# A change to a kernel

A Trainium2 kernel in raw Bass. Each change is traced through the code before it is run; then its result is given, and at the end why.

## The inputs

From the reference program:

~~~python
D_MODEL = 1024
BATCH = 1
SEQ = 512
DEPTH = 2
HEAD_DIM = 64
N_HEADS = 16
DIL_WINDOWS = (128, 512, 2048)
DIL_RATES = (1, 4, 16)
N_DIL = 3
N_KV_HEADS = 2
CMP_STRIDE = 16
CMP_LEN = 32
CMP_HIDDEN = 128
SEL_BLOCK = 64
N_SELECT = 16
SLIDE_WINDOW = 512
D_FF = 2816
Q_BLOCK = 128
ROPE_THETA = 10000.0
EPS = 1e-6
DEPTH_2 = 1
D_MIX = D_MODEL
D_LRU = D_MIX // 2
D_CONV = D_MIX - D_LRU
LRU_HEADS = 8
LRU_HEAD_DIM = D_LRU // LRU_HEADS
LRU_CONV_WIDTH = 4
LRU_C = 8.0
LRU_A_MIN = 0.9
LRU_A_MAX = 0.999
CONV_GROUPS = 8
CONV_GROUP_DIM = D_CONV // CONV_GROUPS
CONF_KERNEL = 31
PEER_HEADS = 8
PEER_N_KEYS = 128
PEER_N_EXPERTS = PEER_N_KEYS ** 2
PEER_D_QUERY = 256
PEER_HALF = PEER_D_QUERY // 2
PEER_TOPK = 16
PEER_BLOCK = 128
_drawn_inputs = setup_inputs
def setup_inputs(seed=0):
    out = dict(first_inputs(seed))
    for name, value in second_inputs(seed + 1).items():
        if name != "x":
            out[name + "_2"] = value
    return out
def setup_inputs(seed=0):
    import zlib
    import numpy as np
    out = dict(_drawn_inputs(seed))
    spreads = {}
    factors = {'a_q_gain': 6.881,
     'a_k_gain': 7.149,
     'kv_norm_g': 4.644,
     'kv_k_gain': 8.0,
     'b_q_gain': 8.0,
     'lru_b_rg_2': 36.591,
     'lru_b_ig_2': 7.661,
     'conf_norm_g_2': 13.964,
     'conf_norm_b_2': 15.289,
     'beta_lru_2': 17.473,
     'beta_conv_2': 18.682,
     'ffn_norm_g_2': 15.642,
     'final_norm_g_2': 8.694,
     'mix_norm_g_2': 2.744}
    for name, (base, spread) in spreads.items():
        noise = np.random.default_rng([zlib.crc32(name.encode()), seed]).standard_normal(out[name].shape)
        drawn = base * np.exp(spread * noise) if base else spread * noise
        out[name] = __import__('jax').numpy.asarray(drawn.astype(out[name].dtype))
    for name, factor in factors.items():
        out[name] = (out[name] * factor).astype(out[name].dtype)
    return out
~~~

## The kernel

This version passes the check below. Parts that the changes do not touch are left out, as marked.

~~~python
import concourse.bass as bass
import numpy as np
from concourse import mybir
from contextlib import ExitStack
F32 = mybir.dt.float32
F32R = mybir.dt.float32r
BF16 = mybir.dt.bfloat16
U32 = mybir.dt.uint32
ALU = mybir.AluOpType
ACT = mybir.ActivationFunctionType
AX = mybir.AxisListType
P = 128
# ... lines 13 to 18 left out
NH = 16
# ... lines 20 to 63 left out
def split_hi(k, i, c):
# ... lines 65 to 68 left out
    k.nc.scalar.activation(k.whi[:, c % 2, :], k.raw[:, c % 2, :], ACT.Copy).then_inc(k.hi_in, 1)
# ... lines 70 to 93 left out
class Ada:
# ... lines 95 to 124 left out
        at = bass.ds(16 * i + 8 * (half + self.base), KT)
# ... lines 126 to 128 left out
    def gains(self, groups):
        k, ve = self.k, self.k.nc.vector
        ve.wait_ge(self.s["read"], groups)
        for g in range(self.base, self.base + groups):
# ... lines 133 to 138 left out
            sub, kind = divmod(g - 11 * l, 3)
# ... lines 140 to 145 left out
def stage_init(k, d):
    nc = k.nc
    with ExitStack() as ctx:
# ... lines 149 to 163 left out
        def _(gp):
            ada.load_c(gp, d)
            for m in range(2 * KT):
                ada.load(gp, d, 0, m)
# ... lines 168 to 295 left out
def stage_ffn(k, name, norm, gate, d=None, ada_base=None):
# ... lines 297 to 301 left out
    with ExitStack() as ctx:
# ... lines 303 to 321 left out
        if ada:
            @blk.gpsimd
            def _(gp):
                ada.load_c(gp, d)
                with gp.Fori(0, 3) as i:
                    for m in range(2 * KT):
                        ada.load(gp, d, i, m)
        @blk.scalar
        def _(act):
            def up(i, c, it):
# ... lines 332 to 335 left out
                nc.scalar.activation(hh[:, bass.ds(2 * i + c, 1), :], sil[:, c % 2:c % 2 + 1, :],
                                     ACT.Copy).then_inc(hid_hi, 1)
# ... lines 338 to 443 left out
def stage_project_dilated(k, d, hf, norm, qkT, vt, mask):
    nc = k.nc
    f = FIRST["qkv"] + 18 * hf
    with ExitStack() as ctx:
# ... lines 448 to 473 left out
        def _(gp):
            gp.wait_ge(s["freed"], 16)
            for i in range(NB):
                gp.dma_start(k.v_dram[i].rearrange("r m n -> m r n"), vt[32 * i:32 * i + 32, 0, :, :]).then_inc(k.v_in, 16)
            gp.wait_ge(k.v_in, 80 * hf + 64)
            gp.dma_start(vt[:, 0, :, :], k.v_dram.rearrange("i r m n -> (r m) i n")).then_inc(k.v_in, 16)
            gp.wait_ge(k.v_in, 80 * hf + 80)
# ... lines 481 to 523 left out
        def _(act):
# ... lines 525 to 527 left out
            with act.Fori(0, 3) as g:
                for c in range(3):
                    split_hi(k, 3 * g, f + 2 * c + 1)
                    if c > 0:
                        for r in range(NB):
                            act.wait_ge(s["tr"], 8 * g + 4 * (c - 1) + r + 5)
                            dst = qkT[:, c - 1, bass.ds(g, 1), :, r * P:(r + 1) * P].rearrange("p a h m -> p (a h) m")
                            nc.scalar.activation(dst, heads(bank(k, 4 + r), 4), ACT.Copy).then_inc(s["trc"], 1)
# ... lines 536 to 585 left out
def stage_attend_dilated(k, d, hf, qkT, vt, mask):
    nc = k.nc
    U = 4 * NB
    with ExitStack() as ctx:
        def sb(name, shape, dt=F32):
            return scratch(k, ctx, name, shape, dt)
        W = 6 * P
        sm = sb("da_sm", [P, 3, 2, W])
# ... lines 594 to 598 left out
        s = signals(k, ctx, "da_", ("s0", "s", "max", "maxed", "neg", "exp", "w", "scaled", "tr", "copied", "pv", "pv0", "high", "o", "back"))
# ... lines 600 to 614 left out
        def _(pe):
            def scores(u):
                p, rq = divmod(u, NB)
# ... lines 618 to 631 left out
            def turn(u, h2, half):
# ... lines 633 to 637 left out
                for j in range(3):
                    at = (3 * half + j) * P
                    last = nc.tensor.transpose(bank(k, 4 + half, P, j * P), sm[:, u % 3, h2, at:at + P], k.ident[:])
# ... lines 641 to 643 left out
            def values(u):
                p, rq = divmod(u, NB)
# ... lines 646 to 681 left out
        def _(act):
            A = nc.scalar.activation
            def exps(u, h2):
                act.wait_ge(s["neg"], 2 * u + h2 + 1)
                A(sm[:, u % 3, h2, :], sm[:, u % 3, h2, :], ACT.Exp, scale=HD ** -0.5, bias=ng[:, u % 3, h2:h2 + 1],
                  accum_out=den[:, u % 3, h2:h2 + 1]).then_inc(s["exp"], 1)
            def copies(u, h2):
                p, rq = divmod(u, NB)
# ... lines 690 to 693 left out
                A(pt0[:, h2, 0:3, rq, :], k.ps[:, 4 * T:4 * T + 480].rearrange("p (i m) -> p i m", i=3)[:, :, 0:HD], ACT.Copy)\
                    .then_inc(s["copied"], 1)
                act.wait_ge(s["tr"], 2 * v + 2)
                A(pt0[:, h2, 3, rq, :], bank(k, 5, HD, HD), ACT.Copy).then_inc(s["copied"], 1)
                if u > 1:
                    act.wait_ge(s["pv"], v - 3)
                A(pt1[:, u % 2, h2, :], bank(k, 5, 2 * P, P), ACT.Copy).then_inc(s["copied"], 1)
            def high(p):
                act.wait_ge(s["pv0"], 2 * p + 2)
                A(out_hi(p), bank(k, 6 + p % 2), ACT.Copy).then_inc(s["high"], 1)
            for h2 in range(2):
                exps(0, h2)
            for u in range(U):
                for h2 in range(2):
                    if u + 1 < U:
                        exps(u + 1, h2)
                    if u % NB == 0 and u and h2 == 0:
                        high(u // NB - 1)
                    copies(u, h2)
            high(U // NB - 1)
        @blk.vector
        def _(ve):
            V = nc.vector
            def maxima(u, h2):
# ... lines 718 to 724 left out
                V.tensor_tensor_reduce(out=blocks(sm[:, u % 3, h2, 0:T]), in0=blocks(bank(k, 2 * h2)), in1=band, scale=1.0,
# ... lines 726 to 728 left out
                V.tensor_tensor_reduce(out=sm[:, u % 3, h2, T:W], in0=bank(k, 2 * h2 + 1, 2 * P),
                                       in1=mask[:, 7:9, :].rearrange("p a m -> p (a m)"), scale=1.0,
# ... lines 731 to 736 left out
            def scaled(u, h2):
# ... lines 738 to 741 left out
                V.tensor_scalar(sm[:, u % 3, h2, :], sm[:, u % 3, h2, :], w[:, u % 3, h2:h2 + 1], None, ALU.mult)\
                    .then_inc(s["scaled"], 1)
            def low(p):
                ve.wait_ge(s["high"], p + 1)
# ... lines 746 to 761 left out
def stage_out_projection(k, name, gate, permuted=False, attention=True, saved=False, lru=None):
    nc = k.nc
    f = FIRST[name]
    with ExitStack() as ctx:
# ... lines 766 to 807 left out
        def _(act):
            for kt in range(KT if attention else 0):
                act.wait_ge(s["tr"], kt + 1)
                nc.scalar.activation(k.xh[:, kt, :], bank(k, kt), ACT.Copy).then_inc(s["hi"], 1)
            for kt in range(0 if lru is None else 4):
                act.wait_ge(s["scaled"], kt + 1)
                nc.scalar.activation(k.xh[:, kt, :], lru[:, kt, :], ACT.Copy).then_inc(s["hi"], 1)
# ... lines 815 to 873 left out
def stage_shared_kv(k, d, mod):
    nc = k.nc
    f = FIRST["wkv"]
    NC = 31
    with ExitStack() as ctx:
# ... lines 879 to 958 left out
        def _(act):
            norm_high(k, act, ct, mod[1], lambda: split_hi(k, 0, f + 1))
            act.wait_ge(k.slab_used, f + 3)
            nc.scalar.activation(ct[:], k.ps[:, 4 * T:6 * T].rearrange("p (i t) -> p i t", i=2),
                                 ACT.Copy).then_inc(s["ct"], 1)
            split_hi(k, 0, f + 2)
            for c in (1, 2):
# ... lines 966 to 976 left out
                for h in range(2):
                    nc.scalar.activation(kT[:, c - 1, h, :], k.ps[0:HD, (4 + h) * T:(5 + h) * T], ACT.Copy)\
# ... lines 979 to 986 left out
            nc.scalar.activation(kcT[:], k.ps[0:HD, 6 * T:6 * T + 64].rearrange("p (h c) -> p h c", h=2)[:, :, 0:NC],
                                 ACT.Copy).then_inc(s["kc"], 1)
        @blk.vector
        def _(ve):
# ... lines 991 to 995 left out
            for i in range(2):
                for part in range(2):
                    for odd in range(2):
                        for h in range(2):
                            src = slice(HD * h, HD * h + HD)
                            last = V.tensor_tensor(win[HD * odd:HD * odd + HD, i, 8 * part:8 * part + 8, h, :],
                                                   blocks[src, i, odd::2, part:part + NC],
                                                   pos[src, i, 16 * part + odd:16 * part + 16:2].unsqueeze(2)
# ... lines 1004 to 1043 left out
def stage_project_nsa(k, d, norm, qT, gates, rs, kk, kc, vz, vcb):
    nc = k.nc
    f = FIRST["wq"]
    with ExitStack() as ctx:
# ... lines 1048 to 1055 left out
        ss = sb("nq_ss", [P, NB, NH])
# ... lines 1057 to 1082 left out
        def _(gp):
# ... lines 1084 to 1137 left out
        def _(act):
            def copies(c):
                for n in range(8 * c, 8 * c + 8):
                    r, i = divmod(n - 8 * c, 2)
                    act.wait_ge(s["tr"], n + 1)
                    nc.scalar.activation(qT[:, i, 4 * c:4 * c + 4, r * P:(r + 1) * P], heads(bank(k, 4 + n % 4), 4),
                                         ACT.Copy).then_inc(s["trc"], 1)
            norm_high(k, act, q[:, 0], norm[1], lambda: split_hi(k, 0, f + 1))
            act.wait_ge(s["const"], 48)
            nc.scalar.activation(wgh[:], wg[:], ACT.Copy).then_inc(s["wgh"], 1)
            for c in range(2):
                if c == 1:
# ... lines 1150 to 1153 left out
                    nc.scalar.activation(gates[:, :, 0:48], bank(k, 5, 4 * 64).rearrange("p (r n) -> p r n", r=NB)[:, :, 0:48],
                                         ACT.Copy).then_inc(s["gcopy"], 1)
                    copies(0)
                split_hi(k, 0, f + 2 * c + 2)
                if c == 0:
                    act.wait_ge(s["keys"], 32)
                    nc.scalar.activation(kc[0:HD, 0, :], kcp[:].rearrange("p v n -> p (v n)"), ACT.Copy)
                    nc.scalar.activation(kk[0:HD, 0, :], kT[:].rearrange("p b v t -> p (b v t)"), ACT.Copy).then_inc(s["keys_hi"], 1)
# ... lines 1162 to 1173 left out
            norm_low(k, ve, q[:, 0], norm[0], norm[1], SUM_BANK, between=lambda: split_lo(k, 0, f + 1))
            ve.wait_ge(s["wgh"], 1)
            V.tensor_tensor(wgl[:], wg[:], wgh[:].bitcast(F32), ALU.subtract).then_inc(s["wgl"], 1)
            V.tensor_tensor(tab[:, :, 0, :], rope[:, :, 0, :], gains[:].to_broadcast([P, NB, HD]), ALU.mult)
            V.tensor_tensor(tab[:, :, 1, 0:32], rope[:, :, 1, 0:32], gains[:, :, 32:64].to_broadcast([P, NB, 32]), ALU.mult)
            V.tensor_tensor(tab[:, :, 1, 32:64], rope[:, :, 1, 32:64], gains[:, :, 0:32].to_broadcast([P, NB, 32]), ALU.mult)\
                .then_inc(s["tab"], 1)
            for c in range(2):
                if c == 1:
                    split_lo(k, 0, f + 2 * c + 1)
                split_lo(k, 0, f + 2 * c + 2)
                if c == 0:
                    ve.wait_ge(s["keys_hi"], 1)
                    V.tensor_tensor(kc[0:HD, 1, :], kcp[:].rearrange("p v n -> p (v n)"), kc[0:HD, 0, :].bitcast(F32), ALU.subtract)
                    V.tensor_tensor(kk[0:HD, 1, :], kT[:].rearrange("p b v t -> p (b v t)"), kk[0:HD, 0, :].bitcast(F32),
                                    ALU.subtract).then_inc(s["keys_lo"], 1)
                    ve.wait_ge(s["tab"], 1)
                for r in range(NB):
                    n = 4 * c + r
                    raw = heads(bank(k, r))
                    ve.wait_ge(s["sq"], n + 1)
                    V.tensor_reduce(ss[:, r, 8 * c:8 * c + 8], heads(sq[:]), AX.X, ALU.add).then_inc(s["red"], 1)
                    if n:
                        ve.wait_ge(s["q"], n)
                    if c == 1:
                        ve.wait_ge(s["tr"], 2 * r + 2)
                    V.tensor_tensor(heads(q[:, r, 0, :]), raw, over_heads(gains[:, 0, :]), ALU.mult)
                    rope_mul(V, raw, heads(a[:]), heads(b[:]), tab[:, r, 0, :], tab[:, r, 1, :]).then_inc(s["mul"], 1)
                    ve.wait_ge(s["mul"], n + 1)
                    ve.sem_inc(s["freed"], 1)
                    V.tensor_tensor(q[:, r, 1, :], a[:], b[:], ALU.add).then_inc(s["q"], 1)
            ve.wait_ge(s["red"], 8)
            V.tensor_scalar(ss[:], ss[:], 1.0 / HD, EPS, ALU.mult, ALU.add).then_inc(s["var"], 1)
            ve.wait_ge(s["std"], 1)
            V.reciprocal(ss[:], rs[:]).then_inc(s["var"], 1)
            ve.wait_ge(s["var"], 2)
            V.tensor_scalar(rs[:], ss[:], HD ** -0.5, None, ALU.mult)
    k.heads += 1
def stage_attend_nsa(k, d, qT, gates, rs, kk, kc, vz, vcb):
    nc = k.nc
    NC, G, PAIRS = 32, 2 * NH, NH // 2
    with ExitStack() as ctx:
        def sb(name, shape, dt=F32):
            return scratch(k, ctx, name, shape, dt)
        qs = sb("na_q", [P, 4, 2, T], F32R)
        sm = sb("na_sm", [P, 4, 10 * P])
        smc = sb("na_smc", [P, 2, NB, 2, NC])
        ptc = sb("na_ptc", [2 * NC, 2, T])
        causal, mcmp = sb("na_causal", [P, T]), sb("na_cmp", [P, NB, NC])
        mx, ng, den = sb("na_mx", [P, 4, NB]), sb("na_ng", [P, 4, NB]), sb("na_den", [P, 4, NB])
        rd, w = sb("na_rd", [P, 2, NB]), sb("na_w", [P, 2, NB])
        mc, dc, rc, wc = (sb("na_" + n, [P, NB, 2]) for n in ("mc", "dc", "rc", "wc"))
        pt = k.h[:].rearrange("p k t -> p (k t)")
        s = signals(k, ctx, "na_", ("const", "qhi0", "qhi", "staged", "s", "maxed", "neg", "exp", "rden", "w", "scaled", "scaled3", "cshift",
                                    "tr", "copied", "pv0", "pv1", "pv2", "pvc", "cmax", "cclamp", "cneg", "cexp", "csum", "cden", "crd", "cw",
                                    "cscaled", "xh", "o"))
        blk = ctx.enter_context(nc.Block(no_gpsimd_drain=True))
        def head(g):
            return 2 * (g // 4) + g % 2, g % 4 // 2
        def span(b):
            return b * (b + 1) // 2 * P, (b + 1) * P
        def item(g, b):
            return 17 * (g // 4) + 4 * (g % 4) + b + (g % 4 > 2)
        def item_c(p):
            return 17 * p + 12
        def chunk(g, c):
            return 13 * (g // 4) + 3 * (g % 4) + c + (g % 4 > 2)
        def chunk_c(p):
            return 13 * p + 9
        CHUNKS = (((0, 0),), ((1, 0), (3, 3 * P)), ((2, 0),))
        WIDTH = (T, T, 2 * P)
        def pt_at(g, c, at, n):
            at += (g % 3) * 10 * P + c * T
            return pt[:, at:at + n]
        def queries(h):
            own, other = slice(HD * (h % 2), HD * (h % 2) + HD), slice(HD - HD * (h % 2), P - HD * (h % 2))
            return own, other, qT[own, :, h // 2, :]
        @blk.sync
        def _(sp):
            sp.dma_start(causal[:], d["mask_causal"]).then_inc(s["const"], 16)
# ... lines 1254 to 1265 stand in the diff
                h, i = head(g)
                u = item(g, b)
                if b == 0 and i == 0:
                    pe.wait_ge(s["staged"], h + 1)
                if u > 1:
                    pe.wait_ge(s["maxed"], u - 1)
                n, at = (b + 1) * P, (2 * i + h // 8) * T
                for part in range(2):
                    last = nc.tensor.matmul(bank(k, u % 2, n), qs[:, h % 4, 1, b * P:(b + 1) * P], kk[:, part, at:at + n],
                                            start=part == 0, stop=part == 1)
                last.then_inc(s["s"], 1)
            def scores_c(p):
                u = item_c(p)
                pe.wait_ge(s["staged"], 2 * p + 2)
                pe.wait_ge(s["maxed"], u - 1)
                at = p // 4 * NC
                for b in range(NB):
                    for h2 in range(2):
                        for part in range(2):
                            last = nc.tensor.matmul(bank(k, u % 2, NC, (2 * b + h2) * NC),
                                                    qs[:, (2 * p + h2) % 4, 0, b * P:(b + 1) * P], kc[:, part, at:at + NC],
                                                    start=part == 0, stop=part == 1)
                last.then_inc(s["s"], 1)
            def room(n):
                if n > 3:
                    pe.wait_ge(s["copied"], n - 3)
                return 2 + n % 4
            def turn(g, c):
                if c == 0:
                    pe.wait_ge(s["scaled"], g + 1)
                    pe.wait_ge(s["scaled3"], g + 1)
                to = room(chunk(g, c))
                for kb, at in CHUNKS[c]:
                    for b in range(kb, NB):
                        src = span(b)[0] + kb * P
                        last = nc.tensor.transpose(bank(k, to, P, at + (b - kb) * P), sm[:, g % 4, src:src + P], k.ident[:])
                last.then_inc(s["tr"], 1)
            def turn_c(p):
                pe.wait_ge(s["cscaled"], p + 1)
                to = room(chunk_c(p))
                for b in range(NB):
                    last = nc.tensor.transpose(k.ps[0:2 * NC, to * T + b * P:to * T + (b + 1) * P],
                                               smc[:, p % 2, b, :, :].rearrange("p h n -> p (h n)"), k.ident[:])
                last.then_inc(s["tr"], 1)
            def values(g, c):
                p = g // 4
                if g % 4 == 1 and c == 0 and p > 1:
                    pe.wait_ge(s["o"], p - 1)
                pe.wait_ge(s["copied"], chunk(g, c) + 1)
                for kb, at in CHUNKS[c]:
                    n = (NB - kb) * P
                    for of in (g - 1, g):
                        h, i = head(of)
                        v = HD + P * (8 * i + 2 * kb + h // 8)
                        to = (6 + p % 2) * T + kb * P
                        last = nc.tensor.matmul(k.ps[HD * (h % 2):HD * (h % 2) + HD, to:to + n], vz[:, v:v + HD],
                                                pt_at(of, c, at, n), start=i == 0 and c == 0, stop=i == 1 and c == 2)
                last.then_inc(s[("pv0", "pv1", "pv2")[c]], 1)
            def values_c(p):
                pe.wait_ge(s["copied"], chunk_c(p) + 1)
                nc.tensor.matmul(bank(k, 6 + p % 2), vcb[:, p // 4, :], ptc[:, p % 2, :], start=False, stop=False)\
                    .then_inc(s["pvc"], 1)
            for g in range(-4, G + 1):
                ahead, now, turned = g + 4 < G, 0 <= g < G, 0 <= g + 1 < G
                odd, even = now and g % 2, g > 1 and g % 2 == 0
                if ahead:
                    scores(g + 4, 0)
                if g % 4 == 3 and now:
                    values_c(g // 4)
                if even:
                    values(g - 1, 1)
                if ahead:
                    scores(g + 4, 1)
                if turned:
                    turn(g + 1, 0)
                if ahead:
                    scores(g + 4, 2)
                if odd:
                    values(g, 0)
                if even:
                    values(g - 1, 2)
                if turned:
                    turn(g + 1, 1)
                if ahead:
                    scores(g + 4, 3)
                if turned:
                    turn(g + 1, 2)
                if g % 4 == 1 and now:
                    turn_c(g // 4)
                if g % 4 == 2 and ahead:
                    scores_c((g + 4) // 4)
        @blk.scalar
        def _(act):
            A = nc.scalar.activation
            own, _, src = queries(0)
            A(qs[own, 0, :, :], src, ACT.Copy).then_inc(s["qhi0"], 1)
            def exps(g, b):
                at, n = span(b)
                if b == 0:
                    act.wait_ge(s["neg"], g + 1)
                A(sm[:, g % 4, at:at + n], sm[:, g % 4, at:at + n], ACT.Exp, scale=rs[:, b, head(g)[0]:head(g)[0] + 1], bias=ng[:, g % 4, b:b + 1],
                  accum_out=den[:, g % 4, b:b + 1]).then_inc(s["exp"], 1)
            def exps_c(p):
# ... lines 1369 to 1378 stand in the diff
                if g > 2:
                    act.wait_ge(s[("pv0", "pv1", "pv2")[c]], (g - 3) // 2 + 1)
                A(pt_at(g, c, 0, WIDTH[c]), bank(k, 2 + n % 4, WIDTH[c]), ACT.Copy).then_inc(s["copied"], 1)
            def copy_c(p):
                n = chunk_c(p)
                act.wait_ge(s["tr"], n + 1)
                if p > 1:
                    act.wait_ge(s["pvc"], p - 1)
                A(ptc[:, p % 2, :], k.ps[0:2 * NC, (2 + n % 4) * T:(3 + n % 4) * T], ACT.Copy).then_inc(s["copied"], 1)
            def out_high(p):
                act.wait_ge(s["pvc"], p + 1)
                act.wait_ge(s["pv2"], 2 * p + 2)
                A(k.xh[:, p, :], bank(k, 6 + p % 2), ACT.Copy).then_inc(s["xh"], 1)
            for g in range(-4, G):
                if g % 4 == 1 and g > 1:
                    out_high(g // 4 - 1)
                for b in range(NB):
                    if 0 <= g + 3 < G:
# ... lines 1397 to 1404 stand in the diff
                if g % 4 == 1 and g > 0:
                    copy_c(g // 4)
                if g % 4 == 3 and g + 1 < G:
                    exps_c((g + 1) // 4)
            out_high(PAIRS - 1)
        @blk.vector
        def _(ve):
            V = nc.vector
            def maximum(g, b):
                u = item(g, b)
                at, n = span(b)
                ve.wait_ge(s["s"], u + 1)
                if b == 0 and g > 3:
                    ve.wait_ge(s["tr"], chunk(g - 4, 2) + 1)
                V.tensor_tensor_reduce(out=sm[:, g % 4, at:at + n], in0=bank(k, u % 2, n), in1=causal[:, T - n:T], scale=1.0,
                                       scalar=-3e38, op0=ALU.add, op1=ALU.max, accum_out=mx[:, g % 4, b:b + 1])\
                    .then_inc(s["maxed"], 1)
            def negative(g):
                ve.wait_ge(s["maxed"], item(g, 3) + 1)
                V.scalar_tensor_tensor(ng[:, g % 4, :], mx[:, g % 4, :], -1.0, rs[:, :, head(g)[0]], ALU.mult, ALU.mult)\
                    .then_inc(s["neg"], 1)
            def weights(g):
                h, i = head(g)
                ve.wait_ge(s["exp"], 4 * g + 4)
                if g > 1:
                    ve.wait_ge(s["scaled3"], g - 1)
                V.reciprocal(rd[:, g % 2, :], den[:, g % 4, :]).then_inc(s["rden"], 1)
                ve.wait_ge(s["rden"], g + 1)
                V.tensor_tensor(w[:, g % 2, :], rd[:, g % 2, :], gates[:, :, NH * (1 + i) + h], ALU.mult).then_inc(s["w"], 1)
            def scale(g, b):
                at, n = span(b)
                if b == 0:
                    ve.wait_ge(s["w"], g + 1)
                last = V.tensor_scalar(sm[:, g % 4, at:at + n], sm[:, g % 4, at:at + n], w[:, g % 2, b:b + 1], None, ALU.mult)
                if b == 2:
                    last.then_inc(s["scaled"], 1)
            def staged(h):
                own, other, src = queries(h)
                ve.wait_ge(*((s["qhi"], h) if h else (s["qhi0"], 1)))
                V.tensor_tensor(qs[other, h % 4, :, :], src, qs[own, h % 4, :, :].bitcast(F32), ALU.subtract)\
                    .then_inc(s["staged"], 1)
            def shifted_c(p):
                u = item_c(p)
                c = smc[:, p % 2]
                groups = c.rearrange("p b h n -> p (b h) n")
                ve.wait_ge(s["s"], u + 1)
                if p > 1:
                    ve.wait_ge(s["tr"], chunk_c(p - 2) + 1)
                V.tensor_tensor(c, bank(k, u % 2, 2 * NB * NC).rearrange("p (b h n) -> p b h n", b=NB, h=2),
                                mcmp[:].unsqueeze(2).to_broadcast([P, NB, 2, NC]), ALU.add).then_inc(s["maxed"], 1)
                ve.wait_ge(s["maxed"], u + 1)
                flat = mc[:].rearrange("p b h -> p (b h)")
                V.tensor_reduce(flat, groups, AX.X, ALU.max).then_inc(s["cmax"], 1)
                ve.wait_ge(s["cmax"], p + 1)
                V.tensor_scalar(flat, flat, -1e29, None, ALU.max).then_inc(s["cclamp"], 1)
                ve.wait_ge(s["cclamp"], p + 1)
                V.tensor_tensor(groups, groups, flat.unsqueeze(2).to_broadcast([P, 2 * NB, NC]), ALU.subtract)\
                    .then_inc(s["cshift"], 1)
                ve.wait_ge(s["cshift"], p + 1)
                V.tensor_tensor(c, c, rs[:, :, 2 * p:2 * p + 2].unsqueeze(3).to_broadcast([P, NB, 2, NC]), ALU.mult)\
                    .then_inc(s["cneg"], 1)
            def scaled_c(p):
                groups = smc[:, p % 2].rearrange("p b h n -> p (b h) n")
                ve.wait_ge(s["cexp"], p + 1)
                if p:
                    ve.wait_ge(s["cscaled"], p)
                flat = dc[:].rearrange("p b h -> p (b h)")
                V.tensor_reduce(flat, groups, AX.X, ALU.add).then_inc(s["csum"], 1)
                ve.wait_ge(s["csum"], p + 1)
                V.tensor_scalar(flat, flat, 1e-30, None, ALU.max).then_inc(s["cden"], 1)
                ve.wait_ge(s["cden"], p + 1)
                V.reciprocal(rc[:].rearrange("p b h -> p (b h)"), flat).then_inc(s["crd"], 1)
                ve.wait_ge(s["crd"], p + 1)
                V.tensor_tensor(wc[:], rc[:], gates[:, :, 2 * p:2 * p + 2], ALU.mult).then_inc(s["cw"], 1)
                ve.wait_ge(s["cw"], p + 1)
                V.tensor_tensor(groups, groups, wc[:].rearrange("p b h -> p (b h)").unsqueeze(2)
                                .to_broadcast([P, 2 * NB, NC]), ALU.mult).then_inc(s["cscaled"], 1)
            def out_low(p):
                ve.wait_ge(s["xh"], p + 1)
                V.tensor_tensor(k.xl[:, p, :], bank(k, 6 + p % 2), k.xh[:, p, :].bitcast(F32), ALU.subtract).then_inc(s["o"], 1)
            staged(0)
            ve.wait_ge(s["const"], 32)
            for g in range(-4, G):
                scaling, ahead, compressed = 0 <= g + 2 < G, g + 4 < G, g % 4 == 3 and g + 1 < G
                if scaling:
                    weights(g + 2)
                if compressed:
                    if scaling:
                        scale(g + 2, 0)
                        scale(g + 2, 1)
# ... lines 1495 to 1498 left out
                if scaling and not compressed:
                    scale(g + 2, 0)
                    scale(g + 2, 1)
                if ahead:
                    maximum(g + 4, 2)
                if scaling:
                    scale(g + 2, 2)
                if g == -4:
                    staged(1)
                elif g % 2 and (g + 7) // 2 < NH:
# ... lines 1509 to 1517 left out
def stage_nsa(k, d, norm, gate):
    nc = k.nc
    with ExitStack() as ctx:
# ... lines 1521 to 1526 left out
        rs = scratch(k, ctx, "nsa_rs", [P, NB, NH])
# ... lines 1528 to 1573 left out
    for n, (tap, to, at, size) in enumerate(((0, 2, 0, T - 2), (1, 1, 0, T - 1), (3, 0, 1, T - 1))):
# ... lines 1575 to 1578 left out
def stage_mixer_in(k, d, norm, z, glu, acc, diag, xc, ls, consts, mx):
    nc = k.nc
    f = FIRST["win"]
    with ExitStack() as ctx:
# ... lines 1583 to 1608 left out
        def _(act):
            def step(i, c):
# ... lines 1611 to 1613 left out
                nc.scalar.activation(z[:, bass.ds(4 * i + 2 * c, 2), :],
                                     bank(k, 2 * (c % 2), 2 * T).rearrange("p (a t) -> p a t", a=2), ACT.Copy)\
# ... lines 1616 to 1620 left out
            nc.scalar.activation(ls[:, 1, :], ls[:, 0, :], ACT.Exp, scale=-1.0).then_inc(mx["ex"], 1)
# ... lines 1622 to 1625 left out
            for c in range(4, 8):
                step(0, c)
                for tap in range(8 * (c - 4), min(8 * (c - 3), TAPS)):
                    nc.scalar.activation(diag[:, tap, :], k.ident[:], ACT.Copy, scale=col(k, "cconv_w", 4 * tap + 3))
# ... lines 1630 to 1677 left out
def stage_branches(k, z, y, glu, acc, diag, xc, wgt, gones, rows, sel, ls, mx):
    nc = k.nc
    with ExitStack() as ctx:
# ... lines 1681 to 1754 left out
        def _(act):
# ... lines 1756 to 1762 left out
            for dr in range(2):
                for t in range(4):
                    A(th[dr][:, t, :], fac[dr][:, t, :], ACT.Tanh, scale=ls[:, 5, 4 * dr + t:4 * dr + t + 1])\
                        .then_inc(s["th"], 1)
            act.wait_ge(s["th"], 8)
            for dr in range(2):
                for t in range(4):
                    A(fac[dr][:, t, :], fac[dr][:, t, :], ACT.Exp, scale=ls[:, 5, 4 * dr + t:4 * dr + t + 1])\
# ... lines 1771 to 1773 left out
            for j in range(BY_PE):
                act.wait_ge(s["dused"], j + 1)
                A(diag[:, j, :], k.ident[:], ACT.Copy, scale=col(k, "cconv_w", 4 * (TAPS - BY_PE + j) + 2))\
# ... lines 1777 to 1795 left out
            A(turned, bank(k, 5)[0:8, :], ACT.Copy).then_inc(s["turn"], 1)
            act.wait_ge(s["var"], 4)
            for i, t in enumerate(CONV_ORDER):
                act.wait_ge(s["n"], i + 1)
                A(y[:, 4 + t, :], acc[:, t, :], ACT.Silu, scale=col(k, "cn_g", t), bias=col(k, "cn_b", t))\
# ... lines 1801 to 1809 left out
            def high(t):
                act.wait_ge(s["scaled"], t + 1)
                A(k.xh[:, 4 + t, :], y[:, 4 + t, :], ACT.Copy).then_inc(s["hi"], 1)
            high(0)
            high(1)
            act.wait_ge(s["ml"], 1)
            A(r8[:, 0, NB:2 * NB], r8[:, 0, NB:2 * NB], ACT.Sqrt).then_inc(s["sl"], 1)
            high(2)
            high(3)
# ... lines 1819 to 1831 left out
                V.tensor_scalar(th[dr], th[dr], -1.0, 0.0, ALU.mult, ALU.max).then_inc(s["one"], 1)
# ... lines 1833 to 1932 left out
def stage_peer(k, d, norm, out):
# ... lines 1934 to 1936 left out
    PAIRS = 4 * 16 + 12 * 4
    with ExitStack() as ctx:
# ... lines 1939 to 2045 left out
        def _(gp):
            asked = [0]
            def load_act(j):
                gp.wait_ge(s["act_free"], j + 1 + 2)
                if j >= 2:
                    gp.wait_ge(s["prod"], 2 * j - 2)
                gp.dma_start(ai[:, j % 2].rearrange("p c t -> p (c t)"), k.act_dram[j]).then_inc(a_in[j % 2], 16)
            def load_gates(m):
                if m >= 2:
                    gp.wait_ge(s["prod"], 4 * m - 4)
                gp.dma_start(gt[:, m % 2].rearrange("p g i t -> p g (i t)"),
                             k.g_dram[:, :, 128 * m:128 * m + 128].rearrange("g p n -> p g n")).then_inc(g_in[m % 2], 16)
            def gather(count):
                for n in range(asked[0], min(asked[0] + count, N_OPS)):
                    if n >= ROWS:
                        gp.wait_ge(s["row_used"], n - ROWS + 1)
                    gp.indirect_dma_start(rows[:, n % ROWS, :], None, d["peer_u" if n < P else "peer_v"],
                                          bass.IndirectOffsetOnAxis(names[:, n % P:n % P + 1], 0)).then_inc(row_in[n % ROWS], 16)
                    asked[0] = n + 1
            gp.wait_ge(s["names"], HEADS)
# ... lines 2066 to 2069 left out
            gp.wait_ge(s["g_free"], 12 + 2)
# ... lines 2071 to 2191 left out
        def _(act):
            A = nc.scalar.activation
            def query_copy(i, c, n):
                act.wait_ge(k.slab_used, 2 * i + n + 3)
                A(qt[:, c % 2].rearrange("p a t -> p (a t)"), bank(k, 6, 2 * T), ACT.Copy).then_inc(s["qc"], 1)
            def score_copy(i, c):
                act.wait_ge(s["smm"], 2 * i + c + 1)
                act.wait_ge(s["ch"], STEPS * (2 * i + c) + 4)
                A(sc[:, c % 2].rearrange("p a r n -> p (a r n)"), bank(k, 4, 2 * T), ACT.Copy).then_inc(s["sc"], 1)
# ... lines 2201 to 2216 left out
            def own_token(i, q):
# ... lines 2218 to 2220 left out
                A(a[:, q % 4, 3, :], dist[:], ACT.Relu, scale=minus_g[:, at], bias=st[:, 2, at]).then_inc(s["act_a"], 1)
            def gates_out(i, q):
# ... lines 2223 to 2226 left out
                A(dst, bank(k, 4 + q % 4).rearrange("p (t i) -> p t i", t=4), ACT.Copy).then_inc(s["g"], 1)
            def his(h, j):
                for half in range(2):
# ... lines 2230 to 2232 left out
                    A(gh[:, j % 2, half, :], pd[:, half, :], ACT.Copy).then_inc(s["hi"], 1)
# ... lines 2234 to 2248 left out
            for j in PLAIN:
                split_hi(k, 0, f + 8 + j + 1)
                if j == PLAIN[1]:
                    act.wait_ge(s["ht3"], 1)
                    A(h_tok[:, NBD, :], bank(k, 6, D), ACT.Copy).then_inc(s["htc3"], 1)
                    exps(0, 7)
                gelus(0, j, 0, f + 8 + j)
            for j in range(3):
                act.wait_ge(s["tr"], j + 1)
                A(st[:, j, :], bank(k, 4 + j, TD), ACT.Copy).then_inc(s["st"], 1)
            A(minus_g[:], bank(k, 6, TD), ACT.Copy, scale=-1.0).then_inc(s["st"], 1)
            A(minus_i[:], bank(k, 4, TD), ACT.Copy, scale=-1.0).then_inc(s["st"], 1)
# ... lines 2261 to 2287 left out
            for half in range(2):
                tail(0, TAIL_AT + half)
                for r in range(NBD):
                    act.wait_ge(s["ht"], NBD * half + r + 1)
                    A(h_tok[:, r, T * half:T * half + T], bank(k, 4 + r), ACT.Copy).then_inc(s["htc"], 1)
# ... lines 2293 to 2659 left out
    def put(name, a, at=0):
# ... lines 2661 to 2706 left out
~~~

## The check

Each version is built for the chip and then run in the instruction-level simulator with its race detector on. The run must end, and the outputs must be finite and agree with the reference within bounds. A version can fail by a data race, a semaphore race, a deadlock, NaN or inf, wrong values, a read of memory that it has not written, or a refusal by the build. The simulator fills memory that was never written with NaN and refuses most reads of bytes that still belong to an earlier tile. The race detector takes semaphore waits and drains, with what follows from them, as order. Queue order serves between TensorE's matmuls and transposes, except in the row-tile case below; on another engine it does not order a compute instruction's write after an earlier compute instruction's read, whatever the distance. It also counts as data races, when nothing orders them, two engines on one PSUM bank and 32-partition quadrant, reads included; two matmuls from different row tiles of one tiling mode into one bank and quadrant; and two Pool instructions in which different Q7 cores both read or both write the same 16 partitions, the cores being counted from each operand's start partition. A wait on an engine's compute instruction covers its earlier compute instructions. Most reads of SBUF or PSUM bytes last written under another tensor's name are refused, padding included.

## Change 1, to the kernel above

~~~diff
--- before.py
+++ after.py
@@ -1254,12 +1254,27 @@
             sp.dma_start(mcmp[:], d["mask_cmp"]).then_inc(s["const"], 16)
         @blk.gpsimd
         def _(gp):
-            for h in range(1, NH):
+            def high(h):
                 own, _, src = queries(h)
-                if h >= 4:
-                    gp.wait_ge(s["s"], item(4 * ((h - 4) // 2) + 2 + h % 2, 3) + 1)
-                    gp.wait_ge(s["s"], item_c((h - 4) // 2) + 1)
                 nc.gpsimd.tensor_copy(qs[own, h % 4, :, :], src).then_inc(s["qhi"], 1)
+            def scale_last(g, casts):
+                at, n = span(3)
+                gp.wait_ge(s["w"], g + 1)
+                gp.wait_ge(s["qhi"], casts)
+                nc.gpsimd.tensor_scalar(sm[:, g % 4, at:at + n], sm[:, g % 4, at:at + n], w[:, g % 2, 3:4], None, ALU.mult)\
+                    .then_inc(s["scaled3"], 1)
+            for h in range(1, 4):
+                high(h)
+            h = 3
+            for g in range(G):
+                scale_last(g, h)
+                p, odd = divmod(g + 5, 4)
+                if g > 2 and odd < 2 and h < NH - 1:
+                    h = 2 * p + odd
+                    gp.wait_ge(s["scaled3"], g + 1)
+                    gp.wait_ge(s["s"], item(4 * (p - 2) + 2 + odd, 3) + 1)
+                    gp.wait_ge(s["s"], item_c(p - 2) + 1)
+                    high(h)
         @blk.tensor
         def _(pe):
             def scores(g, b):
@@ -1369,10 +1384,6 @@
                 act.wait_ge(s["cneg"], p + 1)
                 flat = smc[:, p % 2].rearrange("p b h n -> p (b h n)")
                 A(flat, flat, ACT.Exp).then_inc(s["cexp"], 1)
-            def scale_last(g):
-                at, n = span(3)
-                act.wait_ge(s["w"], g + 1)
-                A(sm[:, g % 4, at:at + n], sm[:, g % 4, at:at + n], ACT.Copy, scale=w[:, g % 2, 3:4]).then_inc(s["scaled3"], 1)
             def copy(g, c):
                 n = chunk(g, c)
                 act.wait_ge(s["tr"], n + 1)
@@ -1397,8 +1408,6 @@
                         exps(g + 3, b)
                     if b == 1 and 0 <= g + 1 < G:
                         copy(g + 1, 0)
-                if 0 <= g + 2 < G:
-                    scale_last(g + 2)
                 for c in range(1, 3):
                     if 0 <= g + 1 < G:
                         copy(g + 1, c)
~~~

### Trace

**Step 1. Hunks.**
- Hunk 1 (Pool): the loop `for h in range(1, NH)` becomes `high(h)`, a new `scale_last(g, casts)` and a driver over `g in range(G)`, G = 32. It touches `qs`, `qT`, `sm` columns of span(3), `w[:, g % 2, 3:4]`, and semaphores `qhi`, `scaled3`, `w`, `s`.
- Hunk 2 (ACT): the definition of `scale_last` with its wait on `w` is removed.
- Hunk 3 (ACT): the call `scale_last(g + 2)` between the exps and `copy(g + 1, 1)` is removed.

**Step 2. Names, shapes, legality.** `span(3)` is (3·4/2·128, 4·128) = (768, 512), so columns 768 to 1279 of the 1280 in `sm[P, 4, 10 * P]`. `sm` and `w` come from `sb` with default F32, so both are SBUF; Pool meets no PSUM operand. The scalar is [128, 1] fp32, the same form Vector uses in `scale`. Input and output both start at partition 0. The Trainium skill does not list `tensor_scalar` among the Pool operations it names, nor forbid it; that leaves a small residue of doubt about the builder. Arithmetic is one fp32 multiply, as the ACT Copy with scale gave.

**Step 3. Order and count of the casts.** `high(1..3)` run first, giving `qhi` = 3, and h = 3.
- g = 0, 1, 2: `g > 2` is false; `scale_last` waits `qhi` ≥ 3.
- g = 3: divmod(8, 4) = (2, 0), h = 4. g = 4: (2, 1), h = 5. g = 5, 6: odd is 2, 3, no cast.
- g = 7: (3, 0), h = 6. g = 8: h = 7. Middle, g = 15: (5, 0), h = 10.
- g = 23: (7, 0), h = 14. g = 24: (7, 1), h = 15. g = 27: h < 15 is false, stop.
Fifteen casts occur in order. The wait with `casts` = h asks for exactly the number already issued, so none waits for a later cast. `scaled3` rises once per g to 32, and `high` after `scale_last(g)` waits g + 1, already issued.

**Step 4. Do different Q7 cores clash?** For odd h, `own` is partitions 64 to 127; counted from the operand start, cores 0 to 3 serve it. `scale_last` covers 0 to 127, so cores 4 to 7 serve 64 to 127. The GPSIMD page of the Trainium skill says consecutive Pool instructions are no barrier between cores, and that a wait on the completion semaphore is needed. From cast to scale: `gp.wait_ge(s["qhi"], casts)`, e.g. high(3) then scale_last(0, 3), high(5) at g = 4 then scale_last(5, 5). From scale to cast: `gp.wait_ge(s["scaled3"], g + 1)` before `high(h)`. Both directions carry a wait. Among high(1), high(2), high(3), the two on 64 to 127 use the same cores and high(2) uses other partitions. Consecutive scale_lasts share one core map.

**Step 5. Are the reuse waits of `qs` the same?** Old: `item(4 * ((h - 4) // 2) + 2 + h % 2, 3)` and `item_c((h - 4) // 2)`. With h = 2p + odd, (h−4)//2 = p − 2 and h % 2 = odd, so the new expressions agree. For h = 4: item(2, 3) = 11, item_c(0) = 12, so `s` ≥ 13. For h = 5: item(3, 3) = 12 + 3 + 1 = 16, `s` ≥ 17. Vector's read of the old own half is covered too, as PE waits `staged` before those scores.

**Step 6. Does `scale_last` on Pool see finished exps?** It waits `w` ≥ g + 1. Vector's `weights(g)` has `ve.wait_ge(s["exp"], 4 * g + 4)` before producing `w`, so all four exps of g are complete. Vector's `scale(g, b)` for b = 0..2 covers columns 0 to 767, disjoint from 768 to 1279. PE's `turn(g, 0)` waits both `scaled` and `scaled3`. The next writer of the slot, `maximum(g + 4, 0)`, waits `tr` ≥ chunk(g, 2) + 1, and PE reached that transpose after waiting `scaled3` ≥ g + 1. ACT's later exps in the slot follow `neg`, after that maximum. Read and write by Pool are therefore fenced.

**Step 7. Can `w[g % 2]` be overwritten early?** `weights(g)` waits `scaled3` ≥ g − 1, which is scale_last(g − 2) now on Pool. Vector's own reads in `scale(g − 2, 0..2)` need an order as well, since queue order is not enough. exps(g, 2) and exps(g, 3) on ACT come after `copy(g − 2, 0)` (loop g − 3, at b == 1), which waits `tr`, and PE gave that after `scaled` ≥ g − 1. So the exp wait closes it without the removed ACT instruction.

**Step 8. What went with ACT's removed wait on `w`?** Remaining ACT writes: `den[:, g % 4]` in exps(g) must follow Vector's reciprocal of g − 4; the wait `neg` ≥ g + 1 covers it, `negative(g)` coming later on Vector than weights(g − 4). `copy` into `pt` waits `tr` and `pv*`; `ptc` waits `pvc`; `smc` waits `cneg`; `xh` waits `pvc` and `pv2`. None names `w`. PSUM banks 2 to 5 stay between PE and ACT by `tr` and `copied`.

**Step 9. Deadlock?** Pool now delays casts behind scaling. From the printed `elif g % 2 and (g + 7) // 2 < NH` Vector appears to stage head (g+7)/2; the call line is left out. On that reading staged(4) falls in Vector's g = 1; high(4) needs scale_last(3), needing `w` = 4 from weights(3), the first action of that iteration. staged(5), g = 3: scale_last(4) needs weights(4), at g = 2. Generally staged(2p) is at 4p − 7, and high(2p) follows scale_last(4p − 5), whose weights open iteration 4p − 7. staged(15) at g = 23 needs scale_last(24), weights at g = 22. The distance is tight but positive.

The score waits of high(2p) are PE loop 4p − 10 products (item(4p−6, 3) and scores_c(p−2)); those of high(2p+1) come from loop 4p − 9. PE's turn that needs scale_last(4p − 4), the first scaling behind high(2p), is in loop 4p − 5, and scale_last(4p − 3) behind high(2p+1) is in loop 4p − 4: both scores are long issued. weights(4p − 4) waits `scaled3` ≥ 4p − 5, which no later cast precedes. No cycle appears.

**Step 10. Semaphores and the end.** `scaled3` and `qhi` each have one incrementing engine, Pool. The block has `no_gpsimd_drain=True`, but scale_last(31) is awaited by PE in turn(31, 0), and Pool's last waits precede that instruction. Nothing of Pool outlives the block.

**Step 11. Weighing.** No fault found. The riskiest new access is the full-width Pool scaling beside odd-head casts on other cores, closed by `gp.wait_ge(s["qhi"], casts)` and `gp.wait_ge(s["scaled3"], g + 1)`. The next risk is the same-iteration dependence of staged(2p) on weights(4p − 5), whose call line is unseen. The forecast is a pass.

Verdict before the run: it passes the check (chance of passing: 90 in 100).

### Result

The version passed the check.

## Why change 1 passed

A near version failed with a data race:

~~~text
RaceCondition: Serialization hazard (Pool instruction with Q7 core 0 reading SBUF partitions 64-79 then Pool instruction with Q7 core 4 reading SBUF partitions 64-79): the earlier instruction is Pool instruction #185 and engine Pool is only synchronized with Pool instructions through #184 when the current instruction issues; two Q7 cores both reading, or both writing, the same 16 SBUF partitions at the same time can corrupt data and hang the Pool engine (seen on trn2 hardware). Make the Pool engine wait for the earlier instruction's completion before it issues the current one.
Earlier instruction:
[cut]
~~~

From that version to this one:

~~~diff
--- before.py
+++ after.py
@@ -1258,16 +1258,19 @@
                 own, _, src = queries(h)
                 nc.gpsimd.tensor_copy(qs[own, h % 4, :, :], src).then_inc(s["qhi"], 1)
-            def scale_last(g):
+            def scale_last(g, casts):
                 at, n = span(3)
                 gp.wait_ge(s["w"], g + 1)
+                gp.wait_ge(s["qhi"], casts)
                 nc.gpsimd.tensor_scalar(sm[:, g % 4, at:at + n], sm[:, g % 4, at:at + n], w[:, g % 2, 3:4], None, ALU.mult)\
                     .then_inc(s["scaled3"], 1)
             for h in range(1, 4):
                 high(h)
+            h = 3
             for g in range(G):
-                scale_last(g)
+                scale_last(g, h)
                 p, odd = divmod(g + 5, 4)
-                h = 2 * p + odd
-                if g > 2 and odd < 2 and h < NH:
+                if g > 2 and odd < 2 and h < NH - 1:
+                    h = 2 * p + odd
+                    gp.wait_ge(s["scaled3"], g + 1)
                     gp.wait_ge(s["s"], item(4 * (p - 2) + 2 + odd, 3) + 1)
                     gp.wait_ge(s["s"], item_c(p - 2) + 1)
~~~

The easiest place to break is the Pool queue, which now mixes two partition maps. For odd h, `high(h)` runs `tensor_copy` on an operand starting at partition 64, so cores 0 to 3 serve 64 to 127. `scale_last` starts at partition 0, so cores 4 to 7 serve those partitions.

The rule comes from the message: two Q7 cores both reading, or both writing, the same 16 partitions need a wait on the earlier instruction's completion. The GPSIMD page of the Trainium skill agrees that consecutive Pool instructions are no barrier, though it describes only a stale read.

The near version had only `gp.wait_ge(s["w"], g + 1)` before the scaling. Its message names core 0 reading 64-79, then core 4 reading 64-79: an odd cast followed by a scaling. The pair is likely `high(3)` and `scale_last(0)`: #185 unsynchronized and order known through #184 fit `high(3)` following `high(2)`.

In the passing version `gp.wait_ge(s["qhi"], casts)` closes that direction, with `casts` = 3 at g = 0. `gp.wait_ge(s["scaled3"], g + 1)` closes the reverse, scaling then odd cast; no run of a version lacking only that line is shown. Keeping h at the last issued cast makes the `qhi` target reachable on every trip.

On a chip. No chip run of this version is shown, and a pass in the simulator leaves that open.

The trace in hindsight. The forecast was right. Step 4 decided it: it counted cores from the operand start and required a wait in both directions, naming both lines. Step 3 backs it: the recount gives 3 initial casts plus h = 4 to 15, fifteen in all, and 32 increments of `scaled3`, so no target exceeds what was issued. The pass settles step 2's doubt about Pool `tensor_scalar` in the builder and step 9's doubt about a cycle. Step 9 read the schedule of `staged` from its `elif` condition, the call being left out; step 8's place for `negative(g)` also rests on left-out lines.

To carry over. When Pool work with different operand start partitions is interleaved on one queue, recount which Q7 core serves each 16 partitions and check for a completion wait in both directions, with a target that counts only instructions already issued.
